# A change to a kernel

A Trainium2 kernel in Tile. Each change is traced through the code before it is run; then its result is given, and at the end why.

## The inputs

From the reference program:

~~~python
D_MODEL = 1024
BATCH = 1
SEQ = 1024
DEPTH = 1
ATTN_W = D_MODEL // 2
N_ATTN_HEADS = 8
HEAD_DIM = ATTN_W // N_ATTN_HEADS
POOL_W = D_MODEL - ATTN_W
POOL_WINDOWS = (2, 4, 8, 16)
POOL_C = POOL_W // len(POOL_WINDOWS)
IN_COLS = 3 * ATTN_W + N_ATTN_HEADS + POOL_W
D_FF = 2816
CONV_W = 3
Q_BLOCK = 128
EPS = 1e-6
kernel_name = "hybrid_fox_pool_convffn_adaln"
_drawn_inputs = setup_inputs
def setup_inputs(seed: int = 0) -> dict:
    key = jax.random.key(seed)
    ks = jax.random.split(key, 18)
    f32 = jnp.float32
    nrm = lambda k, shape, s: jax.random.normal(k, shape, f32) * s
    return {
        "x": nrm(ks[0], (BATCH, SEQ, D_MODEL), 1.0),
        "c": nrm(ks[1], (BATCH, D_MODEL), 1.0),
        "mod_w": nrm(ks[2], (DEPTH, D_MODEL, 6 * D_MODEL), 0.5 * D_MODEL ** -0.5),
        "mod_b": nrm(ks[3], (DEPTH, 6 * D_MODEL), 0.02),
        "norm1_g": 1.0 + nrm(ks[4], (DEPTH, D_MODEL), 0.02),
        "norm2_g": 1.0 + nrm(ks[5], (DEPTH, D_MODEL), 0.02),
        "w_in": nrm(ks[6], (DEPTH, D_MODEL, IN_COLS), D_MODEL ** -0.5),
        "b_f": jax.random.uniform(ks[7], (DEPTH, N_ATTN_HEADS), f32, 1.0, 6.0),
        "pool_w": nrm(ks[8], (DEPTH, len(POOL_WINDOWS), POOL_C, POOL_C), POOL_C ** -0.5),
        "pool_scale": 1.0 + nrm(ks[9], (DEPTH, POOL_W), 0.1),
        "w_out": nrm(ks[10], (DEPTH, ATTN_W + POOL_W, D_MODEL), (ATTN_W + POOL_W) ** -0.5),
        "ffn_up": nrm(ks[11], (DEPTH, D_MODEL, 2 * D_FF), D_MODEL ** -0.5),
        "ffn_conv_w": nrm(ks[12], (DEPTH, CONV_W, 2 * D_FF), CONV_W ** -0.5),
        "ffn_conv_b": nrm(ks[13], (DEPTH, 2 * D_FF), 0.02),
        "ffn_down": nrm(ks[14], (DEPTH, D_FF, D_MODEL), D_FF ** -0.5),
        "final_g": 1.0 + nrm(ks[15], (D_MODEL,), 0.02),
    }
def setup_inputs(seed=0):
    import zlib
    import numpy as np
    out = dict(_drawn_inputs(seed))
    spreads = {}
    factors = {'norm1_g': 8.0, 'norm2_g': 8.0, 'pool_scale': 3.004, 'ffn_conv_b': 8.0, 'final_g': 2.855}
    for name, (base, spread) in spreads.items():
        noise = np.random.default_rng([zlib.crc32(name.encode()), seed]).standard_normal(out[name].shape)
        drawn = base * np.exp(spread * noise) if base else spread * noise
        out[name] = __import__('jax').numpy.asarray(drawn.astype(out[name].dtype))
    for name, factor in factors.items():
        out[name] = (out[name] * factor).astype(out[name].dtype)
    return out
~~~

## The kernel

This version passes the check below. Parts that the changes do not touch are left out, as marked.

~~~python
from contextlib import ExitStack
import concourse.bass as bass
import concourse.tile as tile
from concourse import mybir
from concourse.masks import make_identity
from concourse._compat import with_exitstack
F32 = mybir.dt.float32
R = mybir.dt.float32r
BF16 = mybir.dt.bfloat16
AF = mybir.ActivationFunctionType
ALU = mybir.AluOpType
S = 1024
D = 1024
NH = 8
DH = 64
AW = 512
DFF = 2816
NF = DFF // 128
KT = D // 128
TT = S // 128
# ... lines 21 to 26 stand in the diff
LOJ = 7
SPLIT_AT = 27
WO_AT = 28
WOL = {22: 0, 24: 1, 26: 2, 27: 3}
@with_exitstack
def kernel_body(
    ctx: ExitStack,
    tc: tile.TileContext,
    x, c, mod_w, mod_b, norm1_g, norm2_g, w_in, b_f, pool_w, pool_scale,
    w_out, ffn_up, ffn_conv_w, ffn_conv_b, ffn_down, final_g, out,
):
    nc = tc.nc
    x = x[0]
    out = out[0]
    mod_w, mod_b, w_in, w_out = mod_w[0], mod_b[0], w_in[0], w_out[0]
    ffn_up, ffn_conv_w, ffn_conv_b, ffn_down = ffn_up[0], ffn_conv_w[0], ffn_conv_b[0], ffn_down[0]
    norm1_g, norm2_g, pool_w, pool_scale, b_f = norm1_g[0], norm2_g[0], pool_w[0], pool_scale[0], b_f[0]
    cp = ctx.enter_context(tc.tile_pool(name="cp", bufs=1))
    sb = ctx.enter_context(tc.tile_pool(name="sb", bufs=1))
# ... lines 46 to 49 left out
        return sb.tile(shape, dt, tag=tag, name=name, bufs=bufs)
    def Tv(name, shape=(128, 1024), dt=R):
        return T("v", list(shape), dt, name, 8)
    def Tqk(name, shape=(128, 1024), dt=R):
        return T("qk", list(shape), dt, name, 9)
    def Tp(name, shape=(128, 1024), dt=F32):
        return T("p", list(shape), dt, name, 5)
    def Tpt(name, shape=(128, 512), dt=R):
        return T("pt", list(shape), dt, name, 4)
    def Tfb(name):
        return T("fb", [128, 1024], F32, name, 2)
    def Tmx(name, shape=(128, 1024), dt=F32):
        return T("mx", list(shape), dt, name, 8)
    def Twr(name, shape=(128, 512), dt=F32):
        return T("wr", list(shape), dt, name, 3)
    def Tw(name, shape=(128, 512)):
        return T("w", list(shape), R, name, 6)
    def Ts(name, w, dt=F32):
        return T("sm", [128, 8], dt, name, 16)[:, 0:w]
    def S2(name):
        return ps["b"].tile([128, 1024], F32, tag="s2", name=name, bufs=2)
    def B1(name):
        if "b" in ps:
            return ps["b"].tile([128, 512], F32, tag="b1", name=name, bufs=4)
        return ps["a"].tile([128, 512], F32, tag="a1", name=name, bufs=8)
    def f(ap):
        return ap.bitcast(F32)
    mm = nc.tensor.matmul
# ... lines 78 to 90 left out
    ET = mybir.EngineType
    order = ExitStack()
    order.enter_context(tc.manual_schedule(engines={ET.PE}))
    startup = ExitStack()
    startup.enter_context(tc.manual_schedule(engines={ET.DVE, ET.Activation, ET.Pool}))
    loads = ExitStack()
    loads.enter_context(tc.manual_schedule(engines={ET.SP}))
# ... lines 98 to 101 left out
    HIb = sb.tile([128, KT, S], R, tag="hi", name="HIb", bufs=1)
    LOb = sb.tile([128, KT, S], R, tag="lo", name="LOb", bufs=1)
    HI = [HIb[:, k, :] for k in range(KT)]
    LO = [LOb[:, k, :] for k in range(KT)]
    xt = {}
    def load_x(t):
        xt[t] = Tmx(f"x{t}")
        nc.sync.dma_start(out=xt[t], in_=x[t * 128:(t + 1) * 128, :])
    UCOL = 3 * AW + NH
    su_cols = [0, AW, UCOL + 384]
    su_raw = {}
    su_w = [(Tv(f"suh{i}", (128, KT, 128)), Tv(f"sul{i}", (128, KT, 128))) for i in range(3)]
    def su_load(i, hf):
        raw = su_raw[i, hf] = Twr(f"sur{i}", (128, 4, 128))
        nc.sync.dma_start(out=raw, in_=w_in[hf * 512:(hf + 1) * 512, su_cols[i]:su_cols[i] + 128]
                          .rearrange("(k p) c -> p k c", p=128))
    def su_split(i, hf, eng):
        raw = su_raw[i, hf]
        h, l = su_w[i]
        h, l = h[:, hf * 4:hf * 4 + 4, :], l[:, hf * 4:hf * 4 + 4, :]
        nc.scalar.copy(out=h, in_=raw)
        eng.tensor_sub(out=l, in0=raw, in1=f(h))
    modv = mod_w.rearrange("(k p) (g j b) -> g j p k b", p=128, g=6, b=128)
    mst = {}
    def load_mod_d(j):
        st = []
        for hf in range(2):
            m = (Tqk if j < 4 else Tmx)("mst", (128, 4, 2, 128), F32)
            for g in range(2):
                nc.sync.dma_start(out=m[:, :, g, :], in_=modv[g, j][:, hf * 4:hf * 4 + 4, :])
            st.append(m)
        mst[j] = st
    wv_raw = {}
    wf_raw = cp.tile([128, KT, 8], F32, name="wf_raw")
    def load_wv(vh):
        r = []
        for hf in range(2):
            m = Tp("wvr", (128, 4, 256))
            nc.sync.dma_start(out=m, in_=w_in[hf * 512:(hf + 1) * 512, 2 * AW + vh * 256:2 * AW + vh * 256 + 256]
                              .rearrange("(k p) c -> p k c", p=128))
            r.append(m)
# ... lines 143 to 150 left out
    def warm(n):
        w = B1("warm")
        for _ in range(n):
            mm(w[:, 0:128], lhsT=identb, rhs=identb, start=True, stop=True)
    warm(WARM[0])
    colA = cp.tile([128, 64], F32, name="colA")
    pa = B1("pa")
# ... lines 158 to 164 left out
    ce = Ts("ce", 8)
    nc.scalar.activation(out=ce, in_=c_col, func=AF.Exp, scale=-1.0)
# ... lines 167 to 170 left out
    nc.vector.scalar_tensor_tensor(out=nb, in0=nb, scalar=1.0, in1=n1_col, op0=ALU.add, op1=ALU.mult)
    def rstd_a(ss, name, w=1):
        a = Ts(name + "a", w)
        y = Ts(name + "y", w)
        nc.vector.tensor_scalar(out=a, in0=ss, scalar1=1.0 / D, scalar2=EPS, op0=ALU.mult, op1=ALU.add)
        nc.scalar.activation(out=y, in_=a, func=AF.Sqrt)
        return a, y
    def rstd_b(a, y, name, w=1):
        t = Ts(name + "t", w)
        nc.vector.reciprocal(out=y, in_=y)
        nc.vector.tensor_mul(out=t, in0=y, in1=y)
        nc.vector.scalar_tensor_tensor(out=t, in0=t, scalar=-0.5, in1=a, op0=ALU.mult, op1=ALU.mult)
        nc.vector.scalar_tensor_tensor(out=y, in0=t, scalar=1.5, in1=y, op0=ALU.add, op1=ALU.mult)
# ... lines 184 to 188 left out
    def norm_sq(t):
        if t % 2 == 0:
            sst[t // 2] = Ts("ss", 2)
        junk = Tfb("junk")
        nc.scalar.activation(out=junk, in_=xt[t], func=AF.Square, accum_out=sst[t // 2][:, t % 2:t % 2 + 1])
    def norm_scale(t):
        a, y = rs[t // 2]
        rstd_b(a, y, "n1", 2)
        nc.vector.tensor_scalar(out=xt[t], in0=xt[t], scalar1=y[:, 0:1], scalar2=None, op0=ALU.mult)
        nc.gpsimd.tensor_scalar(out=xt[t + 1], in0=xt[t + 1], scalar1=y[:, 1:2], scalar2=1.0,
                                op0=ALU.mult, op1=ALU.mult)
    def norm_T(t, gs=range(4)):
        for g in gs:
            tp = nps[t, g] = B1("tp")
# ... lines 203 to 206 left out
    def norm_evac(t, g):
        for j in (2 * g, 2 * g + 1):
            if j not in xT:
                xT[j] = (Tp if j < 5 else Tv if j < 7 else Tqk)(f"xT{j}", (128, 1024), F32)
# ... lines 211 to 219 left out
    def mod_pe(j):
        pm = pms[j] = B1("pm")
        for g in range(2):
            for k in range(NV, KT):
                mm(pm[:, 0:2], lhsT=mst[j][1][:, k % 4, g, :], rhs=cact[:, k, 1 - g:3 - g],
                   start=g == 0 and k == NV, stop=False)
    def mod_dve(j, k0=0, k1=KT):
        if k0 == 0:
            accs[j] = Ts2("accd")
        acc = accs[j]
        for k in range(k0, k1):
            m = mst[j][k // 4][:, k % 4]
            if k == 0:
                nc.vector.tensor_scalar(out=acc, in0=m, scalar1=cact[:, 0, 1:2], scalar2=None, op0=ALU.mult)
            else:
                nc.vector.scalar_tensor_tensor(out=acc, in0=m, scalar=cact[:, k, 1:2], in1=acc,
                                               op0=ALU.mult, op1=ALU.add)
    def mod_end(j):
        fresh = j not in pms
        pm = B1("pm") if fresh else pms[j]
        for g in range(2):
            mm(pm[:, 0:2], lhsT=accs[j][:, g, :], rhs=one_z[:, 1 - g:3 - g], start=fresh and g == 0, stop=g == 1)
        nc.scalar.activation(out=A1[:, j:j + 1], in_=pm[:, 1:2], func=AF.Identity, scale=n1_col[:, j:j + 1],
                             bias=nb[:, j:j + 1])
        nc.scalar.activation(out=H1[:, j:j + 1], in_=pm[:, 0:1], func=AF.Identity, bias=mb_col[:, j:j + 1])
    def Ts2(name):
        return Tpt(name, (128, 2, 128), F32)
    def make_hT(j, ch, eng):
        sl = slice(ch * 512, (ch + 1) * 512)
        raw = xT[j][:, sl]
        t = (Tpt if j < 5 else Twr if ch == 0 else Tmx)("hf", (128, 512), F32)
        nc.scalar.activation(out=HI[j][:, sl], in_=raw, func=AF.Identity, scale=A1[:, j:j + 1], bias=H1[:, j:j + 1])
        nc.scalar.activation(out=t, in_=raw, func=AF.Identity, scale=A1[:, j:j + 1], bias=H1[:, j:j + 1])
        eng.tensor_sub(out=LO[j][:, sl], in0=t, in1=f(HI[j][:, sl]))
    def su_mm(j, ch, parts=(0, 1, 2)):
        if j == 0 and 0 in parts:
            su_ps.update({(i, ch): B1(f"psu{i}{ch}") for i in range(3)})
        for n in parts:
            w, act = ((0, HI), (0, LO), (1, HI))[n]
            for i in range(3):
                mm(su_ps[i, ch], lhsT=su_w[i][w][:, j, :], rhs=act[j][:, ch * 512:(ch + 1) * 512],
                   start=j == 0 and n == 0, stop=j == KT - 1 and n == 2)
    su_ps = {}
    su_dst = [lambda ch, i=i: su_ps[i, ch] for i in range(3)]
    dm = Ts("dm", 1)
    nc.scalar.activation(out=dm, in_=ones[:, 0:1], func=AF.Sqrt)
    def wv_gen(vh, r):
        n, g = (264, 3) if vh == 0 else (256, 4)
        mk = Tqk if vh == 0 else Tmx
        for k0 in range(0, KT, g):
            k1 = min(k0 + g, KT)
            h, l = mk("wvh", (128, g, n), R), mk("wvl", (128, g, n), R)
            for a in range(k0, k1):
                r.append((h[:, a - k0, :], l[:, a - k0, :]))
            a = k0
            while a < k1:
                b = min(k1, (a // 4 + 1) * 4)
                raw = wv_raw[vh][a // 4][:, a % 4:a % 4 + b - a, :]
                hh, ll = h[:, a - k0:b - k0, 0:256], l[:, a - k0:b - k0, 0:256]
                nc.scalar.copy(out=hh, in_=raw)
                nc.gpsimd.tensor_sub(out=ll, in0=raw, in1=f(hh))
                a = b
            if vh == 0:
                rf = wf_raw[:, k0:k1, :]
                hh, ll = h[:, 0:k1 - k0, 256:264], l[:, 0:k1 - k0, 256:264]
                nc.scalar.copy(out=hh, in_=rf)
                nc.vector.tensor_sub(out=ll, in0=rf, in1=f(hh))
            yield
    def make_wv(vh):
        r = []
        for _ in wv_gen(vh, r):
            pass
        return r
    rs = {}
    def norm_pair(t):
        rs[t // 2] = rstd_a(sst[t // 2], "n1", 2)
# ... lines 296 to 346 left out
    for j in range(4, KT):
        load_mod_d(j)
    load_wv(0)
    nc.sync.dma_start(out=wf_raw, in_=w_in[:, 3 * AW:3 * AW + 8].rearrange("(k p) c -> p k c", p=128))
    w0 = []
    w0g = wv_gen(0, w0)
    for j in range(KT):
        if j > 0:
            su_mm(j, 0, (0,))
        if j + 1 < KT:
            mod_end(j + 1)
            if j + 2 < KT:
# ... lines 359 to 361 left out
        if j + 1 < KT:
# ... lines 363 to 365 left out
        for i in {1: (0, 1), 2: (2,)}.get(j, ()):
            su_split(i, 1, nc.gpsimd)
        if j == 6:
            next(w0g, 0)
        su_mm(j, 1)
    next(w0g, 0)
# ... lines 372 to 381 left out
    pb = B1("pb")
    nc.tensor.transpose(pb[:, 0:100], rowsB[0:100, :], ident[0:100, 0:100])
    nc.tensor.transpose(pb[:, 100:188], rowsC[0:88, :], ident[0:88, 0:88])
    nc.vector.tensor_copy(out=colB, in_=pb[:, 0:188])
    n2_col, psc_col, cb_col = colB[:, 0:8], colB[:, 8:12], colB[:, 12:56]
    cw_col = [colB[:, 56 + 44 * w:56 + 44 * (w + 1)] for w in range(3)]
    bfb = cp.tile([128, NH], F32, name="bfb")
    nc.sync.dma_start(out=bfb, in_=b_f.partition_broadcast(128))
    invc = cp.tile([128, 16], F32, name="invc")
    for i in range(16):
# ... lines 392 to 437 stand in the diff
        elif g == 4:
            nc.vector.scalar_tensor_tensor(out=A2, in0=pmc, scalar=1.0, in1=mb_col[:, 32:40],
                                           op0=ALU.add, op1=ALU.add)
            nc.vector.tensor_mul(out=A2, in0=A2, in1=n2_col)
        else:
            col = Ts("gcol", 8)
            nc.vector.tensor_add(out=col, in0=pmc, in1=mb_col[:, 8 * g:8 * g + 8])
            yield
# ... lines 446 to 451 stand in the diff
    def wsplit(src, c0, hf):
        raw = Twr("wraw", (128, 4, 128))
        nc.sync.dma_start(out=raw, in_=src[hf * 512:(hf + 1) * 512, c0:c0 + 128].rearrange("(k p) c -> p k c", p=128))
        h, l = Tw("wh", (128, 4, 128)), Tw("wl", (128, 4, 128))
        nc.scalar.copy(out=h, in_=raw)
        nc.gpsimd.tensor_sub(out=l, in0=raw, in1=f(h))
        return h, l
    def unit_gen(src, c0, name, res):
        t = [B1(name), B1(name)]
        yield from unit_steps(src, c0, lambda ch: t[ch])
        res(lambda ch: t[ch])
        yield
    def unit_steps(src, c0, dst):
        for hf in range(2):
            h, l = wsplit(src, c0, hf)
            for k in range(4):
                kk = hf * 4 + k
                for ch in range(2):
                    for w, act, p0, p1 in ((h, HI, True, False), (h, LO, False, False), (l, HI, False, True)):
                        mm(dst(ch), lhsT=w[:, k, :], rhs=act[kk][:, ch * 512:(ch + 1) * 512],
                           start=kk == 0 and p0, stop=kk == KT - 1 and p1)
                        if (kk, ch) != (KT - 1, 1) or not p1:
                            yield
    def unit(src, c0, name):
        s = S2(name)
# ... lines 477 to 521 stand in the diff
        n = 264 if vh == 0 else 256
        for t in range(TT):
            if t % 4 == 0:
                for p in (2 * vh, 2 * vh + 1):
                    vt[p, t // 4] = Tv(f"vt{p}", (128, 4, 2, 128))
            pv = B1("psv")
            for k in range(KT):
                h, l = w[k]
                ts_ = slice(t * 128, (t + 1) * 128)
                mm(pv[:, 0:n], lhsT=HI[k][:, ts_], rhs=h, start=k == 0, stop=False)
                mm(pv[:, 0:n], lhsT=HI[k][:, ts_], rhs=l, start=False, stop=False)
                mm(pv[:, 0:n], lhsT=LO[k][:, ts_], rhs=h, start=False, stop=k == KT - 1)
            for i, p in enumerate((2 * vh, 2 * vh + 1)):
                v = vt[p, t // 4]
                src = pv[:, i * 128:(i + 1) * 128].rearrange("p (a b) -> p a b", b=64)
                nc.scalar.copy(out=v[:, t % 4, :, 0:64], in_=src)
                nc.vector.tensor_sub(out=v[:, t % 4, :, 64:128], in0=src, in1=f(v[:, t % 4, :, 0:64]))
            if vh == 0:
                nc.vector.tensor_add(out=fl[:, t, :], in0=pv[:, 256:264], in1=bfb)
            yield
    def chain(*gens):
        for g in gens:
            yield from g
    def take(gen, n):
        for _ in range(n):
            if next(gen, 1) == 1:
                return
    modg = chain(*(mod_vec_gen(g) for g in (2, 3, 4, 5)))
# ... lines 550 to 565 stand in the diff
    nc.vector.scalar_tensor_tensor(out=e_, in0=fl, scalar=-1.0, in1=fl, op0=ALU.mult, op1=ALU.min)
    nc.scalar.activation(out=e_, in_=e_, func=AF.Exp)
    nc.vector.tensor_scalar_add(u_, e_, 1.0)
    nc.scalar.activation(out=l_, in_=u_, func=AF.Ln)
    nc.vector.scalar_tensor_tensor(out=e_, in0=u_, scalar=-1.0, in1=e_, op0=ALU.add, op1=ALU.subtract)
    nc.vector.reciprocal(out=u_, in_=u_)
    nc.vector.tensor_mul(out=e_, in0=e_, in1=u_)
    nc.vector.tensor_sub(out=l_, in0=l_, in1=e_)
    for _ in range(3):
        take(v1, 1)
        take(modg, 1)
    lf = cp.tile([128, TT, NH], F32, name="lf")
    nc.vector.scalar_tensor_tensor(out=lf, in0=fl, scalar=0.0, in1=l_, op0=ALU.min, op1=ALU.subtract)
    pf = B1("pf")
    lf2 = lf.rearrange("p a b -> p (a b)")
    mm(pf[:, 0:64], lhsT=tri, rhs=lf2, start=True, stop=True)
    mm(pf[:, 64:128], lhsT=ones, rhs=lf2, start=True, stop=True)
    Fc = cp.tile([128, TT, NH], F32, name="Fc")
    run_ = Tpt("frun", (128, TT, NH), F32)
    nc.vector.tensor_copy(out=run_, in_=pf[:, 64:128].rearrange("p (a b) -> p a b", b=NH))
    for t in range(1, TT - 1):
        nc.vector.tensor_add(out=run_[:, t, :], in0=run_[:, t, :], in1=run_[:, t - 1, :])
    nc.vector.tensor_copy(out=Fc[:, 0, :], in_=pf[:, 0:8])
    nc.vector.tensor_add(out=Fc[:, 1:8, :], in0=pf[:, 8:64].rearrange("p (a b) -> p a b", b=NH), in1=run_[:, 0:7, :])
# ... lines 590 to 596 stand in the diff
    nc.vector.tensor_copy(out=FT, in_=pft[0:64, 0:128])
    fd = dr.tile([TT, NH, 128], F32, name="fd")
    nc.sync.dma_start(out=fd.rearrange("a b c -> (a b) c"), in_=FT)
    class Item:
        def __init__(self, h, ch):
            self.h, self.ch = h, ch
            self.p, self.hb = h // 2, h % 2
        def begin(self):
            h, p, ch = self.h, self.p, self.ch
            self.P = []
            if ch == 0:
                if self.hb == 0:
                    mixed[p] = Tmx(f"mix{p}")
                Fb = Tfb("Fb")
                nc.sync.dma_start(out=Fb.rearrange("p (a b) -> p a b", b=128),
                                  in_=fd[:, h, :].partition_broadcast(128))
# ... lines 613 to 619 stand in the diff
            pt = Tp("P")
            mns = []
            for n0 in range(0, L, 512):
                n1 = min(n0 + 512, L)
# ... lines 624 to 630 stand in the diff
                nc.vector.tensor_tensor_reduce(out=pt[:, n0:n1], in0=s[:, 0:n], in1=Fb[:, n0:n1], scale=1.0,
                                               scalar=3.0e38, op0=ALU.add, op1=ALU.min, accum_out=mn)
                mns.append(mn)
# ... lines 634 to 645 stand in the diff
            for kb in range(2):
                k0 = (2 * kp + kb) * 128
                if diag and kb == 1:
                    nc.tensor.transpose(tp[:, 256:384], P[1][:, k0:k0 + 128], ident)
                else:
                    for i in range(2):
                        o = kb * 256 + i * 128
                        nc.tensor.transpose(tp[:, o:o + 128], P[i][:, k0:k0 + 128], ident)
            W = 384 if diag else 512
            ph, pl = Tpt("ph"), Tpt("pl")
            nc.scalar.copy(out=ph[:, 0:W], in_=tp[:, 0:W])
            nc.vector.tensor_sub(out=pl[:, 0:W], in0=tp[:, 0:W], in1=f(ph[:, 0:W]))
            return ph, pl
        def values(self, kp, pp, lo):
            x_ = pp[lo]
            diag = kp == self.ch
            cc = self.ch % 2
            if cc == 0 and kp == 0 and not lo:
                pvs[self.h, self.ch // 2] = B1("pv")
            pv = pvs[self.h, self.ch // 2]
            for kb in range(2):
                b = 2 * kp + kb
                V = vt[self.p, b // 4][:, b % 4, self.hb, :]
                if diag and kb == 1:
                    o = pv[:, cc * 256 + 128:cc * 256 + 256]
                    sl = slice(256, 384)
                else:
# ... lines 673 to 723 stand in the diff
        po = pos[dh, t] = B1("po")
        for n, k in enumerate(KORD):
            h, l = wo[dh, k]
            mm(po, lhsT=HI[k][:, ts_], rhs=h, start=n == 0, stop=False)
            yield
            mm(po, lhsT=HI[k][:, ts_], rhs=l, start=False, stop=False)
            yield
            mm(po, lhsT=LO[k][:, ts_], rhs=h, start=False, stop=n == KT - 1)
            yield
    wog = [wo_gen(0, t) for t in range(4)]
    def wo_fill():
        for m in (15, 3, 3):
            for g in wog:
                for _ in range(m):
# ... lines 738 to 757 stand in the diff
            def fill(w):
                nonlocal q, npos
                m = min(q, -(-q * w // npos))
                take(src, m)
# ... lines 762 to 793 stand in the diff
    hns = {}
    def wo_finish(dh, t):
        ds_ = slice(dh * 512, (dh + 1) * 512)
        if dh == 0:
            x1.append(Tqk(f"x1{t}", (128, 1024), F32))
            nc.sync.dma_start(out=x1[t], in_=x[t * 128:(t + 1) * 128, :])
        tmp = Tpt("ot", (128, 512), F32)
        nc.vector.tensor_mul(out=tmp, in0=pos[dh, t], in1=g1b[:, ds_])
        nc.vector.tensor_add(out=x1[t][:, ds_], in0=x1[t][:, ds_], in1=tmp)
        if dh == 1:
            xn = Tp("xn")
            ss = Ts("ss2", 1)
            nc.scalar.activation(out=xn, in_=x1[t], func=AF.Square, accum_out=ss)
            y = rstd_of(ss, "n2")
            nc.vector.tensor_scalar(out=xn, in0=x1[t], scalar1=y, scalar2=None, op0=ALU.mult)
            hns[t] = xn
    def make_h2T(t):
        ts_ = slice(t * 128, (t + 1) * 128)
        xn = hns[t]
        hn = Tp("hn")
        for g in range(2):
            tp = B1("tp2")
# ... lines 816 to 818 left out
            for q in range(4):
                j = g * 4 + q
                o, i_ = hn[:, j * 128:(j + 1) * 128], tp[:, q * 128:(q + 1) * 128]
                if g == 0:
                    nc.scalar.activation(out=o, in_=i_, func=AF.Identity, scale=A2[:, j:j + 1], bias=H2[:, j:j + 1])
                else:
                    nc.vector.tensor_scalar(out=o, in0=i_, scalar1=A2[:, j:j + 1], scalar2=H2[:, j:j + 1],
                                            op0=ALU.mult, op1=ALU.add)
        hv = hn.rearrange("p (a b) -> p a b", b=128)
        nc.scalar.copy(out=HIb[:, :, ts_], in_=hv)
        eng = nc.gpsimd if t < 6 else nc.vector
        eng.tensor_sub(out=LOb[:, :, ts_], in0=hv, in1=f(HIb[:, :, ts_]))
    for t in range(4):
        take(wog[t], 3)
        wo_finish(0, t)
    take(wo_gen(0, 4), 99)
    wo_finish(0, 4)
    load_wo(1, 0, Tmx)
    ps_ctx.close()
    ps["b"] = ctx.enter_context(tc.tile_pool(name="psb", bufs=1, space=bass.MemoryType.PSUM))
    for t in range(5, TT):
        take(wo_gen(0, t), 99)
        wo_finish(0, t)
        load_wo(1, t - 4, Tmx if t < 7 else Tv)
    for t in range(TT):
        take(wo_gen(1, t), 99)
# ... lines 845 to 851 left out
    def conv(s, jj, name):
        t = Tp(name)
        nc.scalar.activation(out=t, in_=s, func=AF.Identity, scale=cw_col[2][:, jj:jj + 1], bias=cb_col[:, jj:jj + 1])
        for sh, w in ((1, 1), (2, 0)):
            nc.vector.scalar_tensor_tensor(out=t[:, sh:S], in0=s[:, 0:S - sh], scalar=cw_col[w][:, jj:jj + 1],
                                           in1=t[:, sh:S], op0=ALU.mult, op1=ALU.add)
        return t
    act = {}
    def up(j):
# ... lines 861 to 871 left out
        ah, al = Tmx("ah", dt=R), Tmx("al", dt=R)
        nc.scalar.copy(out=ah, in_=tv)
        nc.vector.tensor_sub(out=al, in0=tv, in1=f(ah))
        act[j] = (ah, al)
    def up_first():
        s = [S2("sg"), S2("sv")]
        w = []
        for g in range(2):
            h, l = Tv("w0h", (128, KT, 128)), Tv("w0l", (128, KT, 128))
            for hf in range(2):
                raw = Twr("wraw", (128, 4, 128))
                nc.sync.dma_start(out=raw, in_=ffn_up[hf * 512:(hf + 1) * 512, g * DFF:g * DFF + 128]
                                  .rearrange("(k p) c -> p k c", p=128))
                ks = slice(hf * 4, hf * 4 + 4)
                nc.scalar.copy(out=h[:, ks, :], in_=raw)
                nc.gpsimd.tensor_sub(out=l[:, ks, :], in0=raw, in1=f(h[:, ks, :]))
            w.append((h, l))
        for ch in range(2):
            sl = slice(ch * 512, (ch + 1) * 512)
            for g in range(2):
                h, l = w[g]
                for k in range(KT):
                    for ww, a_, first, last in ((h, HI, True, False), (h, LO, False, False), (l, HI, False, True)):
                        mm(s[g][:, sl], lhsT=ww[:, k, :], rhs=a_[k][:, sl],
                           start=k == 0 and first, stop=k == KT - 1 and last)
# ... lines 897 to 900 left out
    def load_wd(j):
        h, l = Tv("wdh"), Tv("wdl")
        for dh in range(2):
            ds_ = slice(dh * 512, (dh + 1) * 512)
            raw = Twr("wdr")
            nc.sync.dma_start(out=raw, in_=ffn_down[j * 128:(j + 1) * 128, ds_])
            nc.gpsimd.tensor_mul(out=raw, in0=raw, in1=g2b[:, ds_])
            nc.scalar.copy(out=h[:, ds_], in_=raw)
            nc.gpsimd.tensor_sub(out=l[:, ds_], in0=raw, in1=f(h[:, ds_]))
        wd[j] = (h, l)
    fin = {}
    def down(js, tiles, last=False):
        for t in tiles:
            ts_ = slice(t * 128, (t + 1) * 128)
            for dh in range(2):
                ds_ = slice(dh * 512, (dh + 1) * 512)
                pd = B1("pd")
                for n, j in enumerate(js):
                    ah, al = act[j]
                    h, l = wd[j]
                    mm(pd, lhsT=ah[:, ts_], rhs=h[:, ds_], start=n == 0, stop=False)
                    mm(pd, lhsT=ah[:, ts_], rhs=l[:, ds_], start=False, stop=False)
                    mm(pd, lhsT=al[:, ts_], rhs=h[:, ds_], start=False, stop=n == len(js) - 1)
                nc.vector.tensor_add(out=x1[t][:, ds_], in0=x1[t][:, ds_], in1=pd)
                if last:
                    if dh == 0:
                        o = Tp("ofin")
                        ss = Ts("ss3", 2)
                        fin[t] = (o, ss)
                    nc.scalar.activation(out=o[:, ds_], in_=x1[t][:, ds_], func=AF.Square,
                                         accum_out=ss[:, dh:dh + 1])
            if last and t > 0:
                finish(t - 1)
    def finish(t):
        o, ss = fin[t]
        st = Ts("st3", 1)
        nc.vector.tensor_add(out=st, in0=ss[:, 0:1], in1=ss[:, 1:2])
        y = rstd_of(st, "n3")
        for dh in range(2):
            ds_ = slice(dh * 512, (dh + 1) * 512)
            nc.vector.scalar_tensor_tensor(out=o[:, ds_], in0=x1[t][:, ds_], scalar=y, in1=fgb[:, ds_],
                                           op0=ALU.mult, op1=ALU.mult)
            nc.sync.dma_start(out=out[t * 128:(t + 1) * 128, ds_], in_=o[:, ds_])
    G = 2
    groups = [list(range(a, a + G)) for a in range(0, NF, G)]
    for n, js in enumerate(groups):
# ... lines 947 to 955 left out
    finish(TT - 1)
_INS = ['x', 'c', 'mod_w', 'mod_b', 'norm1_g', 'norm2_g', 'w_in', 'b_f', 'pool_w', 'pool_scale', 'w_out',
        'ffn_up', 'ffn_conv_w', 'ffn_conv_b', 'ffn_down', 'final_g']
_OUTS = [((1, S, D), 'float32')]
def kernel(**inputs):
# ... lines 961 to 963 left out
    from concourse import mybir as _mybir
    from concourse.bass_utils import run_bass_kernel_spmd as _run
    nc = _bacc.Bacc("TRN2", target_bir_lowering=False, num_devices=1, dynamic_dma_scratch_size=1024)
    arrays, args = {}, []
    for name in _INS:
        a = _np.ascontiguousarray(inputs[name])
        arrays[f"in_{name}_dram"] = a
        args.append(nc.dram_tensor(f"in_{name}_dram", a.shape, _mybir.dt.from_np(a.dtype), kind="ExternalInput").ap())
    for i, (shape, dtype) in enumerate(_OUTS):
        dt = _mybir.dt.from_np(_np.dtype(dtype))
        args.append(nc.dram_tensor(f"out_{i}_dram", shape, dt, kind="ExternalOutput").ap())
# ... lines 975 to 979 left out
~~~

## The check

Each version is built for the chip and then run in the instruction-level simulator with its race detector on. The run must end, and the outputs must be finite and agree with the reference within bounds. A version can fail by a data race, a semaphore race, a deadlock, NaN or inf, wrong values, a read of memory that it has not written, or a refusal by the build. The simulator fills memory that was never written with NaN and refuses most reads of bytes that still belong to an earlier tile. Tile gives a tile its slot at its first write; tiles of one tag take their slots in the order in which the code first writes them, while other ready work may be reordered; a deadlock over slots is found when the kernel is built.

## Change 1, to the kernel above

~~~diff
--- before.py
+++ after.py
@@ -21,6 +21,9 @@
 EPS = 1e-6
 BIG = 1e30
 WINS = (2, 4, 8, 16)
+ZORD = ('q1', 'k1', 'q2', 'k2', 'u2', 'q3', 'k3', 'u1', 'u0')
+NB = (1, 1)
+ENG = {mybir.EngineType.DVE, mybir.EngineType.Activation}
 QUOTA = [3 * q for q in [5, 6, 7, 9, 5] + [3, 5, 6, 2, 3, 5, 6, 2] * 2 + [5, 7, 9, 5, 6, 7, 9] + [5, 6, 8, 9]]
 WARM = (16, 80, 15, 15, 10)
 NV = 6
@@ -392,46 +395,62 @@
         nc.gpsimd.memset(invc[:, i:i + 1], 1.0 / (i + 1))
     mixed = {}
     qk = {}
-    def evac_q(p, psq):
+    def evac_q_gen(p, psq):
         qs = [Tqk(f"qa{p}"), Tqk(f"qb{p}")]
+        lo = Tqk(f"ql{p}")
         for ch in range(2):
             sl = slice(ch * 512, (ch + 1) * 512)
-            for q, a, b in ((qs[0], 0, 64), (qs[1], 64, 0)):
-                src = psq(ch)[a:a + 64, :]
-                nc.scalar.activation(out=q[a:a + 64, sl], in_=src, func=AF.Copy, scale=-0.125)
-                nc.vector.scalar_tensor_tensor(out=q[b:b + 64, sl], in0=src, scalar=-0.125,
-                                               in1=f(q[a:a + 64, sl]), op0=ALU.mult, op1=ALU.subtract)
-        qk[p] = qs
-    def evac_k(p, psk):
-        r = [Tqk(f"k{n}{p}") for n in range(4)]
+            nc.scalar.activation(out=qs[0][:, sl], in_=psq(ch), func=AF.Copy, scale=-0.125)
+        yield
         for ch in range(2):
             sl = slice(ch * 512, (ch + 1) * 512)
-            for i, (a, b) in enumerate(((0, 64), (64, 0))):
-                kh, kl = r[2 * i], r[2 * i + 1]
-                src = psk(ch)[a:a + 64, :]
-                nc.scalar.copy(out=kh[a:a + 64, sl], in_=src)
-                nc.vector.tensor_sub(out=kl[a:a + 64, sl], in0=src, in1=f(kh[a:a + 64, sl]))
-        for i, (a, b) in enumerate(((0, 64), (64, 0))):
-            for kk in r[2 * i:2 * i + 2]:
-                nc.sync.dma_start(out=f(kk[b:b + 64, :]), in_=f(kk[a:a + 64, :]))
-        qk[p] += r
+            nc.vector.scalar_tensor_tensor(out=lo[:, sl], in0=psq(ch), scalar=-0.125, in1=f(qs[0][:, sl]),
+                                           op0=ALU.mult, op1=ALU.subtract)
+        nc.sync.dma_start(out=f(qs[1][64:128, :]), in_=f(qs[0][64:128, :]))
+        nc.sync.dma_start(out=f(qs[1][0:64, :]), in_=f(lo[64:128, :]))
+        nc.sync.dma_start(out=f(qs[0][64:128, :]), in_=f(lo[0:64, :]))
+        qk[p] = qs
+        yield
+    def evac_k_gen(p, psk):
+        k0, k1, kl = [Tqk(f"k{n}{p}") for n in range(3)]
+        for ch in range(2):
+            sl = slice(ch * 512, (ch + 1) * 512)
+            nc.scalar.copy(out=k0[:, sl], in_=psk(ch))
+        yield
+        for ch in range(2):
+            sl = slice(ch * 512, (ch + 1) * 512)
+            nc.vector.tensor_sub(out=kl[:, sl], in0=psk(ch), in1=f(k0[:, sl]))
+        nc.sync.dma_start(out=f(k1[64:128, :]), in_=f(k0[64:128, :]))
+        nc.sync.dma_start(out=f(k1[0:64, :]), in_=f(k0[64:128, :]))
+        nc.sync.dma_start(out=f(k0[64:128, :]), in_=f(k0[0:64, :]))
+        qk[p] += [k0, k1, kl]
+        yield
     md = dr.tile([2, D], F32, name="md")
     A2 = cp.tile([128, 8], F32, name="A2")
     H2 = cp.tile([128, 8], F32, name="H2")
     def mod_vec_gen(g):
         acc = Tmx("macc")
+        rows = []
         for k in range(KT):
-            m = Tmx("mrow")
-            nc.sync.dma_start(out=m, in_=mod_w[k * 128:(k + 1) * 128, g * D:(g + 1) * D])
+            while len(rows) < min(k + 2, KT):
+                m = Tmx("mrow")
+                r = len(rows) * 128
+                nc.sync.dma_start(out=m, in_=mod_w[r:r + 128, g * D:(g + 1) * D])
+                rows.append(m)
+            if k == 0:
+                yield
+            m = rows[k]
             if k == 0:
                 nc.vector.tensor_scalar(out=acc, in0=m, scalar1=cact[:, 0, 1:2], scalar2=None, op0=ALU.mult)
             else:
                 nc.vector.scalar_tensor_tensor(out=acc, in0=m, scalar=cact[:, k, 1:2], in1=acc,
                                                op0=ALU.mult, op1=ALU.add)
             yield
+        yield
         pm = B1("pmv")
         for j in range(KT):
             mm(pm[:, 2 * j:2 * j + 2], lhsT=acc[:, j * 128:(j + 1) * 128], rhs=ones[:, 0:2], start=True, stop=True)
+        yield
         pmc = pm[:, 0:16].rearrange("p (j two) -> p j two", two=2)[:, :, 0]
         if g == 3:
             nc.vector.tensor_add(out=H2, in0=pmc, in1=mb_col[:, 24:32])
@@ -446,6 +465,7 @@
             pg = B1("pg")
             nc.tensor.transpose(pg[0:8, 0:128], col, ident)
             gr = Tpt("gr", (8, 128), F32)
+            yield
             nc.vector.tensor_copy(out=gr, in_=pg[0:8, 0:128])
             nc.sync.dma_start(out=md[0 if g == 2 else 1, :].rearrange("(a b) -> a b", b=128), in_=gr)
         yield
@@ -477,45 +497,48 @@
         for _ in unit_steps(src, c0, lambda ch: s[:, ch * 512:(ch + 1) * 512]):
             pass
         return s
-    def pool_group(g, us, mk):
+    def pool_gen(g, us):
         w = WINS[g]
         u = Tmx(f"mix{4 + g}")
+        mixed[4 + g] = u
         for ch in range(2):
             nc.scalar.copy(out=u[:, ch * 512:(ch + 1) * 512], in_=us(ch))
+        raw = Twr("pwr", (128, 128))
+        nc.sync.dma_start(out=raw, in_=pool_w[g])
+        yield
         cur = u
         sh = 1
         while sh < w:
-            nx = mk("pw", dt=F32)
+            nx = Tqk("pw", dt=F32)
             nc.gpsimd.tensor_add(out=nx[:, sh:S], in0=cur[:, sh:S], in1=cur[:, 0:S - sh])
-            nc.vector.tensor_copy(out=nx[:, 0:sh], in_=cur[:, 0:sh])
+            nc.gpsimd.tensor_copy(out=nx[:, 0:sh], in_=cur[:, 0:sh])
             cur = nx
             sh *= 2
-        nc.vector.tensor_mul(out=cur[:, 0:w - 1], in0=cur[:, 0:w - 1], in1=invc[:, 0:w - 1])
-        nc.vector.tensor_sub(out=cur[:, 0:w - 1], in0=cur[:, 0:w - 1], in1=u[:, 0:w - 1])
+            yield
+        whl = Twr("pwh", (128, 256), R)
+        wh, wl = whl[:, 0:128], whl[:, 128:256]
+        nc.scalar.copy(out=wh, in_=raw)
+        nc.gpsimd.tensor_sub(out=wl, in0=raw, in1=f(wh))
+        nc.gpsimd.tensor_mul(out=cur[:, 0:w - 1], in0=cur[:, 0:w - 1], in1=invc[:, 0:w - 1])
+        nc.gpsimd.tensor_sub(out=cur[:, 0:w - 1], in0=cur[:, 0:w - 1], in1=u[:, 0:w - 1])
+        yield
         nc.vector.scalar_tensor_tensor(out=cur[:, w - 1:S], in0=cur[:, w - 1:S], scalar=1.0 / w, in1=u[:, w - 1:S],
                                        op0=ALU.mult, op1=ALU.subtract)
-        raw = Twr("pwr", (128, 128))
-        nc.sync.dma_start(out=raw, in_=pool_w[g])
-        wh, wl = Tw("pwh", (128, 128)), Tw("pwl", (128, 128))
-        nc.scalar.copy(out=wh, in_=raw)
-        nc.vector.tensor_sub(out=wl, in0=raw, in1=f(wh))
-        d = []
-        def split():
-            dh, dl = Tqk("dh"), Tqk("dl")
-            nc.scalar.copy(out=dh, in_=cur)
-            nc.vector.tensor_sub(out=dl, in0=cur, in1=f(dh))
-            d.extend((dh, dl))
-        def finish():
-            dh, dl = d
-            for ch in range(2):
-                sl = slice(ch * 512, (ch + 1) * 512)
-                pp = B1("pp")
-                mm(pp, lhsT=wh, rhs=dh[:, sl], start=True, stop=False)
-                mm(pp, lhsT=wh, rhs=dl[:, sl], start=False, stop=False)
-                mm(pp, lhsT=wl, rhs=dh[:, sl], start=False, stop=True)
-                nc.scalar.activation(out=u[:, sl], in_=pp, func=AF.Copy, scale=psc_col[:, g:g + 1])
-        mixed[4 + g] = u
-        return split, finish
+        yield
+        dh, dl = Tqk("dh"), Tqk("dl")
+        nc.scalar.copy(out=dh, in_=cur)
+        yield
+        nc.vector.tensor_sub(out=dl, in0=cur, in1=f(dh))
+        yield
+        for ch in range(2):
+            sl = slice(ch * 512, (ch + 1) * 512)
+            pp = B1("pp")
+            mm(pp, lhsT=wh, rhs=dh[:, sl], start=True, stop=False)
+            mm(pp, lhsT=wh, rhs=dl[:, sl], start=False, stop=False)
+            mm(pp, lhsT=wl, rhs=dh[:, sl], start=False, stop=True)
+            yield
+            nc.scalar.activation(out=u[:, sl], in_=pp, func=AF.Copy, scale=psc_col[:, g:g + 1])
+            yield
     vt = {}
     fl = cp.tile([128, TT, NH], F32, name="fl")
     def v_gen(vh, w):
@@ -550,16 +573,17 @@
     next(w0g, 0)
     next(w0g, 0)
     load_wv(1)
-    evac_q(0, su_dst[0])
+    take(evac_q_gen(0, su_dst[0]), 9)
     v0 = v_gen(0, w0)
     for _ in range(TT):
         take(v0, 1)
         take(modg, 1)
     take(v0, 1)
-    evac_k(0, su_dst[1])
+    take(evac_k_gen(0, su_dst[1]), 9)
     w1 = make_wv(1)
     v1 = v_gen(1, w1)
-    pool3 = pool_group(3, su_dst[2], Tqk)
+    pool3 = pool_gen(3, su_dst[2])
+    take(pool3, 5)
     def t64(name):
         return Tpt(name, (128, TT, NH), F32)
     e_, u_, l_ = t64("lfe"), t64("lfu"), t64("lfl")
@@ -590,7 +614,6 @@
     for _ in range(2):
         take(v1, 1)
         take(modg, 1)
-    pool3[0]()
     pft = B1("pft")
     nc.tensor.transpose(pft[0:64, 0:128], Fc.rearrange("p a b -> p (a b)"), ident)
     FT = Tpt("FT", (64, 128), F32)
@@ -613,7 +636,8 @@
                 fbs[h] = Fb
         def scores(self, b):
             i = 2 * self.ch + b
-            Q, Kh, Kl = qk[self.p][self.hb], qk[self.p][2 + 2 * self.hb], qk[self.p][3 + 2 * self.hb]
+            Q, Kh, Kl = qk[self.p][self.hb], qk[self.p][2 + self.hb], qk[self.p][4]
+            hs = slice(self.hb * 64, self.hb * 64 + 64)
             Fb = fbs[self.h]
             L = (i + 1) * 128
             q = Q[:, i * 128:(i + 1) * 128]
@@ -624,7 +648,7 @@
                 n = n1 - n0
                 s = B1("s")
                 mm(s[:, 0:n], lhsT=q, rhs=Kh[:, n0:n1], start=True, stop=False)
-                mm(s[:, 0:n], lhsT=q, rhs=Kl[:, n0:n1], start=False, stop=n1 < L)
+                mm(s[:, 0:n], lhsT=q[hs, :], rhs=Kl[hs, n0:n1], start=False, stop=n1 < L)
                 if n1 == L:
                     mm(s[:, n - 128:n], lhsT=identb, rhs=maskb, start=False, stop=True)
                 mn = Ts("mn", 1)
@@ -634,12 +658,18 @@
             if len(mns) > 1:
                 mn = Ts("mn", 1)
                 nc.vector.tensor_tensor(out=mn, in0=mns[0], in1=mns[1], op=ALU.min)
-            rs, ri = Ts("rs", 1), Ts("ri", 1)
-            nc.scalar.activation(out=pt[:, 0:L], in_=pt[:, 0:L], func=AF.Exp, scale=-1.0, bias=mn, accum_out=rs)
+            self.P.append((pt[:, 0:L], mn))
+        def exp(self, b):
+            pt, mn = self.P[b]
+            rs = Ts("rs", 1)
+            nc.scalar.activation(out=pt, in_=pt, func=AF.Exp, scale=-1.0, bias=mn, accum_out=rs)
+            self.P[b] = pt, rs
+        def norm(self, b):
+            pt, rs = self.P[b]
+            ri = Ts("ri", 1)
             nc.vector.reciprocal(out=ri, in_=rs)
-            nc.gpsimd.tensor_scalar(out=pt[:, 0:L], in0=pt[:, 0:L], scalar1=ri, scalar2=1.0,
-                                    op0=ALU.mult, op1=ALU.mult)
-            self.P.append(pt)
+            nc.gpsimd.tensor_scalar(out=pt, in0=pt, scalar1=ri, scalar2=1.0, op0=ALU.mult, op1=ALU.mult)
+            self.P[b] = pt
         def trans(self, kp):
             P, diag = self.P, kp == self.ch
             tp = B1("tpp")
@@ -673,51 +703,108 @@
                     o = pv[:, cc * 256:cc * 256 + 256]
                     sl = slice(kb * 256, kb * 256 + 256)
                 mm(o, lhsT=V, rhs=x_[:, sl], start=b == 0 and not lo, stop=bool(lo and diag and kb == 1))
-            if diag and cc == 1 and lo:
+        def out_gen(self):
+            if self.ch % 2:
                 half = self.ch // 2
+                pv = pvs[self.h, half]
                 tv = Tpt("tv", (64, 512), F32)
                 nc.scalar.copy(out=tv, in_=pv[64:128, :])
+                yield
                 nc.vector.tensor_add(out=mixed[self.p][self.hb * 64:self.hb * 64 + 64, half * 512:(half + 1) * 512],
                                      in0=pv[0:64, :], in1=tv)
+                yield
     fbs, pvs = {}, {}
     take(v1, 99)
     items = [Item(h, ch) for h in range(NH) for ch in range(4)]
     NI = len(items)
-    later = {}
-    now = [0]
-    def at(n, fn):
-        later.setdefault(min(n, NI - 1), []).append(fn)
-    def pool_at(pg, g):
-        n = now[0] + (1 if g == 0 else 2)
-        at(n, pg[0])
-        at(n + 1, pg[1])
+    urgent, lazy = [], []
+    def bg(nu, nl):
+        for tasks, n in ((urgent, nu), (lazy, nl)):
+            while tasks and n > 0:
+                if next(tasks[0], 1) == 1:
+                    tasks.pop(0)
+                else:
+                    n -= 1
+    units = []
+    for n in ZORD:
+        p = int(n[1])
+        c0 = {"q": p * 128, "k": AW + p * 128, "u": UCOL + p * 128}[n[0]]
+        units.append((n, p, c0))
+    wready = []
+    def w_gen(c0, hf):
+        raw = Twr("wraw", (128, 4, 128))
+        nc.sync.dma_start(out=raw, in_=w_in[hf * 512:(hf + 1) * 512, c0:c0 + 128]
+                          .rearrange("(k p) c -> p k c", p=128))
+        yield
+        h, l = Tw("wh", (128, 4, 128)), Tw("wl", (128, 4, 128))
+        nc.scalar.copy(out=h, in_=raw)
+        nc.gpsimd.tensor_sub(out=l, in0=raw, in1=f(h))
+        wready.append((h, l))
+        yield
+    HORD = (1, 0)
+    def w_next():
+        for n, p, c0 in units:
+            for hf in HORD:
+                yield w_gen(c0, hf)
+    w_it = w_next()
+    def w_push():
+        g = next(w_it, None)
+        if g:
+            next(g)
+            urgent.append(g)
     def z_fill():
-        for p in range(1, 4):
-            yield from unit_gen(w_in, p * 128, "zq", lambda s: evac_q(p, s))
-            yield from unit_gen(w_in, AW + p * 128, "zk", lambda s: evac_k(p, s))
-        for g in (2, 1, 0):
-            yield from unit_gen(w_in, UCOL + g * 128, "zu",
-                                lambda s: pool_at(pool_group(g, s, Tqk), g))
+        for n, p, c0 in units:
+            t = [B1("z"), B1("z")]
+            for i, hf in enumerate(HORD):
+                w_push()
+                while not wready:
+                    print("WLATE", n)
+                    assert urgent
+                    bg(1, 0)
+                h, l = wready.pop(0)
+                for m in range(4):
+                    k = 3 - m if hf == 1 else m
+                    kk = hf * 4 + k
+                    for ch in range(2):
+                        for w, act, p0, p1 in ((h, HI, True, False), (h, LO, False, False), (l, HI, False, True)):
+                            mm(t[ch], lhsT=w[:, k, :], rhs=act[kk][:, ch * 512:(ch + 1) * 512],
+                               start=i == 0 and m == 0 and p0, stop=i == 1 and m == 3 and p1)
+                            if not (i == 1 and m == 3 and ch == 1 and p1):
+                                yield
+            dst = lambda ch, t=t: t[ch]
+            if n[0] == "u":
+                g = pool_gen(p, dst)
+                next(g)
+                lazy.insert(0, g)
+            else:
+                urgent.insert(0, (evac_q_gen if n[0] == "q" else evac_k_gen)(p, dst))
+            yield
     filler = z_fill()
     quota = QUOTA
-    def split_mixed(m, chs=(0, 1)):
+    def split_gen(m, chs=(0, 1)):
         for ch in chs:
             sl = slice(ch * 512, (ch + 1) * 512)
             nc.scalar.copy(out=HI[m][:, sl], in_=mixed[m][:, sl])
+            yield
             nc.vector.tensor_sub(out=LO[m][:, sl], in0=mixed[m][:, sl], in1=f(HI[m][:, sl]))
+        yield
     KORD = (7, 0, 1, 2, 6, 5, 4, 3)
     wo = {}
     def load_wo(dh, n, mk):
+        take(load_wo_gen(dh, n, mk), 9)
+    def load_wo_gen(dh, n, mk):
         ds_ = slice(dh * 512, (dh + 1) * 512)
         h2_, l2_ = mk("woh", (128, 2, 512), R), mk("wol", (128, 2, 512), R)
         for i in range(2):
             k = KORD[2 * n + i]
             raw = Twr("wor")
             nc.sync.dma_start(out=raw, in_=w_out[k * 128:(k + 1) * 128, ds_])
+            yield
             h, l = h2_[:, i, :], l2_[:, i, :]
             nc.scalar.copy(out=h, in_=raw)
             nc.gpsimd.tensor_sub(out=l, in0=raw, in1=f(h))
             wo[dh, k] = (h, l)
+            yield
     pos = {}
     def wo_gen(dh, t):
         ts_ = slice(t * 128, (t + 1) * 128)
@@ -738,20 +825,28 @@
                     next(g)
                     yield
     wofill = wo_fill()
-    at(1, pool3[1])
     def attention():
+        for _ in range(2):
+            w_push()
+        bg(9, 0)
+        lazy.extend((pool3, modg))
         for n in range(2):
             items[n].begin()
-            items[n].scores(0)
-            items[n].scores(1)
+            for b in range(2):
+                items[n].scores(b)
+            for b in range(2):
+                items[n].exp(b)
+            for b in range(2):
+                items[n].norm(b)
+        late = []
         for n, it in enumerate(items):
-            now[0] = n
             nx = items[n + 2] if n + 2 < NI else None
             if n == SPLIT_AT:
                 take(filler, 999)
-                at(NI - 2, lambda: split_mixed(3, (0,)))
+                bg(9, 0)
                 for k in KORD[:-1]:
-                    at(n + (0 if k not in (5, 4) else 1 if k == 5 else 2), lambda k=k: split_mixed(k))
+                    lazy.append(split_gen(k))
+                lazy.append(split_gen(3, (0,)))
             src = filler if n < WO_AT else wofill
             q = quota[n]
             npos = 3 + 3 * it.ch
@@ -762,32 +857,64 @@
                 q -= m
                 npos -= w
             if nx:
+                while len(qk.get(nx.p, ())) < 5:
+                    if not urgent:
+                        print("LATE", n)
+                        take(filler, 3)
+                    bg(1, 0)
                 nx.begin()
                 nx.scores(0)
             pp = it.trans(0)
+            for g in late:
+                take(g, 1)
+            if nx:
+                nx.exp(0)
+            bg(*NB)
             for kp in range(1, it.ch + 1):
                 p2 = it.trans(kp)
+                if kp == 1:
+                    for g in late:
+                        take(g, 9)
+                    late = []
+                    if nx:
+                        nx.norm(0)
                 fill(2)
                 it.values(kp - 1, pp, 0)
                 fill(1)
                 it.values(kp - 1, pp, 1)
                 pp = p2
+                bg(*NB)
             if nx:
                 nx.scores(1)
+                if it.ch == 0:
+                    for g in late:
+                        take(g, 9)
+                    late = []
+                    nx.norm(0)
+                nx.exp(1)
+            for g in late:
+                take(g, 9)
+            late = []
             fill(2)
             it.values(it.ch, pp, 0)
             fill(1)
             it.values(it.ch, pp, 1)
-            if n < 26:
-                take(modg, 1)
-            for fn in later.pop(n, []):
-                fn()
+            if nx:
+                late.append(norm_gen(nx))
+            late.append(it.out_gen())
             if n in WOL:
-                load_wo(0, WOL[n], Tv if WOL[n] < 3 else Tmx)
-    attention()
+                urgent.append(load_wo_gen(0, WOL[n], Tv if WOL[n] < 3 else Tmx))
+        for g in late:
+            take(g, 9)
+        bg(99, 99)
+    def norm_gen(it):
+        it.norm(1)
+        yield
+    with tc.manual_schedule(engines=ENG):
+        attention()
     take(wofill, 999)
     take(modg, 99)
-    split_mixed(3, (1,))
+    take(split_gen(3, (1,)), 9)
     g1b = Tfb("g1b")
     nc.sync.dma_start(out=g1b, in_=md[0, :].partition_broadcast(128))
     x1 = []
~~~

### Trace

1. The hunks, in order.
 - Constants: `ZORD`, `NB = (1, 1)`, `ENG` (DVE and Activation).
 - `evac_q_gen`, `evac_k_gen`: tag `qk` (9 slots), five kept tiles per pair plus a passing `ql`; halves are moved by DMA.
 - `mod_vec_gen`: two `mrow` in flight, tag `mx` (8), and more yields.
 - `pool_gen`: tags `mx`, `wr` (3), `qk`; the small copies move to gpsimd.
 - Setup: `take(evac_..., 9)`, `take(pool3, 5)`.
 - `scores`: the `Kl` product over 64 rows; `exp`, `norm` and `out_gen` split off.
 - `bg`, `w_gen`, `z_fill`: tags `wr`, `w` (6), `a1` banks.
 - `split_gen`, `load_wo_gen`: now generators, tags `mx`, `v`, `wr`.
 - `attention`: calls `bg(*NB)`, under `manual_schedule(engines=ENG)`.

2. Is the new Q/K layout right? `qs[1][64:128]` and `qs[1][0:64]` get high and low of the odd head. `qs[0][64:128]` is read by the first DMA before the third overwrites it with `lo[0:64]`. `k0` and `k1` hold the high part twice. The full product gives (qh+ql)·kh, and `q[hs, :]` with `Kl[hs, n0:n1]` adds qh·kl, both operands starting at partition 0 or 64. The order of dependent DMAs comes from Tile's dependency tracking. Closed.

3. Are the operands legal? `lo` takes one PSUM input (`psq(ch)`) and one SBUF input. Every gpsimd operation in `pool_gen` has SBUF operands (`cur`, `u`, `invc`, `raw`, `wh`), so the Trainium skill's PSUM page, which bars GpSimd from PSUM, is respected. Closed.

4. Does `qk` overflow 9? At `evac_q_gen(0)` there are six `wvh`/`wvl` plus qa, qb, ql = 9. At q1 (filler step 48, n=2), head 0's scores are over (item 3's were issued at n=1), so pair 0 keeps 3, pool3 at most 3 (cur, dh, dl), q1 adds 3: 9. At k1 (after n=4): 3 + 2 + 3 = 8. At k2 (after n=12), pair 1 keeps 3, so 3 + 5 = 8. Closed at these places.

5. Are Q and K in time? Units take 48 filler steps. Quotas sum to 96 for n=0..4, 96 for n=5..12 and 96 for n=13..20. Pair 1 is complete in n=5 (needed at 6), pair 2 in n=13 (needed at 14). Pair 3 needs step 336, but n=22 begins at 288 + 15 = 303. The `while len(qk.get(nx.p, ())) < 5` loop then pulls `take(filler, 3)` until k3 is there. It only prints and continues. Filler totals become about 336 + 21 + 27 = 384 after n=23 (u1 done), 399, 417, and 432 in n=26 (u0 done).

6. PSUM `a1`, 8 banks: current z 2, z awaiting evacuation 2, pv 1 (`late` drains before the next pv starts), pmv 1, pp 1, and one of s/tpp: 8. Closed.

7. How many lazy steps are owed? `bg` charges one per yield, and a pop is free.
 - `pool3`: 1+4+1+1+1+1+4 = 13 yields, 5 taken, 8 left.
 - `modg`: g=2 and g=5 have 14 each (1+8+1+1+1+1+1), g=3 and g=4 have 12 each: 52. Taken before attention: 8+3+2 = 13. Left 39.
 - u2 (w=8): 12 yields less the first `next(g)`, 11. u1: 10. u0: 9.
 Before any split the debt is 8+39+11+10+9 = 77.

8. How many are paid? `bg(*NB)` runs once after `trans(0)` and once per kp ≥ 1, so ch+1 times: 10 per head. Other calls inside the items are `bg(1, 0)` or `bg(9, 0)`, with no lazy step. Through n=23: 60; n=24: 61; n=25: 63; n=26: 66; n=27: 70; n=28: 71; n=29: 73; n=30: 76; n=31: 80. The splits are appended at n=27 behind the remaining 11, so the first `split_gen(7)` step is number 78, in n=31.

9. Is `mx` free for macc and mrow before that? g=5 reaches its `pm` near lazy step 54, in n=22. The mixes then are 7, 6, 0, 1, 2: 5+3 = 8. mix5 comes at the end of n=23, after macc is dead. Closed, tightly.

10. When does `load_wo_gen(0, 3, Tmx)` first write? `WOL` has 27: 3, and `urgent.append(load_wo_gen(...))` runs at the end of n=27. The load from n=26 was drained by `bg(9, 0)` at the start of n=27. At n=28 the only bg does the `wor` DMA. At the first bg of n=29 comes `nc.scalar.copy(out=h, in_=raw)`, the first write of `woh`, tag `mx`.

11. Which `mx` tiles are live there? mix0, mix1, mix2 and mix3 (mix3 first written by item 25's `out_gen`, in n=26), plus mix4, 5, 6 and 7 (u0 is finished by `take(filler, 999)` at the latest). Each is still read by a later `split_gen`: `nc.scalar.copy(out=HI[m]...)`, then the DVE subtract. The passing code ran splits of five chunks at the end of n=27 before `load_wo`; here none has run. Eight live tiles fill eight slots and `woh` needs a ninth.

12. Can a split overtake? Attention is traced under `tc.manual_schedule(engines=ENG)` with Activation included, so ACT keeps code order. The `woh` copy stands before every split's `scalar.copy`. No mix is released until its split's ACT copies have run, and those stand behind the copy waiting for a slot. That is a cycle, on every schedule.

13. A second fault: at n=28 `fill(2)` takes ceil(15·2/3) = 10 steps of `wofill`, covering k = 7, 0, 1 and part of 2. No `HI[k]` has been replaced by `split_gen`, so the matmuls read the old normalised activations. The filler has ended and nothing orders the split earlier. Even without the lazy backlog only five split steps would precede it. That would give finite wrong values.

14. `wr`: pool3's `whl` is written at n=0 with no wraw pending, so two of three slots are used. `w`: the current pair plus two ready pairs is 6. No failure follows from these.

15. Ranking: the slot cycle on `mx` at n=29 (step 12) is certain and is found while the kernel is built. The stale `HI` reads (step 13) are equally certain but would show only in a completed run. The forecast is a deadlock over slots, with wrong values behind it.

Verdict before the run: it deadlocks (chance of passing: 4 in 100).

### Result

The version deadlocked.

~~~text
DeadlockException: Deadlock detected!
Tile g2b_5268 (needed by I-5269, InstDMACopy from kernel.py::976) is waiting for a slot of tag 'fb' of pool 'sb' (bufs=2); all of that tag's slots are held by Fb_4054, g1b_4616.
Tile woh_4277 (needed by I-4354, InstTensorCopy from kernel.py::804) is waiting for a slot of tag 'mx' of pool 'sb' (bufs=8); all of that tag's slots are held by mix0_1538, mix1_2151, mix2_2875, mix3_3648, mix4_4130, mix5_3874, mix6_3144, mix7_1223.
Tile wor_4682 (needed by I-4683, InstDMACopy from kernel.py::801) is waiting for a slot of tag 'wr' of pool 'sb' (bufs=3); all of that tag's slots are held by pwh_4020, wor_4279, wor_4382.
If the tiles on a line above must be live at the same time, raise bufs= for their tag or give some of them another tag.
  line 1102, in kernel: with _tile.TileContext(nc, schedule_with_timeline_sim=True) as tc:
~~~

## Trying a fix

Steps 10 to 13 found it: `woh_4277` at I-4354 is the copy that needs a ninth `mx` slot beside `mix0_1538` to `mix7_1223`; the `wr` and `fb` lines stand behind it. Seven splits must precede both that copy and `wofill`; mix3's waits for item 29's output.

~~~diff
--- before.py
+++ after.py
@@ -847,5 +847,4 @@
                 for k in KORD[:-1]:
                     lazy.append(split_gen(k))
-                lazy.append(split_gen(3, (0,)))
             src = filler if n < WO_AT else wofill
             q = quota[n]
@@ -903,4 +902,8 @@
                 late.append(norm_gen(nx))
             late.append(it.out_gen())
+            if n == SPLIT_AT:
+                bg(0, 99)
+            if n == NI - 2:
+                lazy.append(split_gen(3, (0,)))
             if n in WOL:
                 urgent.append(load_wo_gen(0, WOL[n], Tv if WOL[n] < 3 else Tmx))
~~~

At the end of n=27 about 9 pool steps and 21 split steps remain, within 99. Seven `mx` slots come free before `woh` is written, and every `HI[k]` that `wofill` reads is replaced. Half 0 of mix3 is split after item 29's `out_gen`. `modg` should be finished by n=23, so no `macc` is wanted in the drain. The risk is a fault in the never-completed tail, such as `a1` banks or later values. Chance of passing: 82 in 100.

The patched version passed the check.

The check passed; the patched version was not run on a chip. The patch cures the fault, splits before `wofill` included. It gives up spreading the work over n=28 to 31. "Seven splits must precede both" is too strong: `woh` and `wol` need two slots, and splits 5 and 4 could be queued later. "Seven `mx` slots come free before `woh` is written" holds only as code order: the seven splits stand ahead of the `woh` copy, but that copy waits for just one free slot. Moving mix3's split was not tested alone.

## Why change 1 failed

The rule is code order on a manually scheduled engine plus a slot taken at first write: an engine's write waiting for a slot holds back the later reads on that engine that would free one. It comes from the code and the stated check. The kernel before the change called its first splits directly ahead of `load_wo`, so the reads that free the slots stood before the write in code order.

On a chip. The build stops while the instructions are being ordered, so no program exists and nothing reaches a chip.

The trace in hindsight. Steps 10 to 13 decided it, and the message confirms the eight holders and the waiting copy. Step 8 counts every `bg` call as a paid step ("Through n=23: 60"). Only 58 steps exist before u1, which is queued by the last `fill(1)` of n=23, so two calls are idle and 13 steps, not "the remaining 11", stand ahead at n=27. The first split stays in n=31. Step 14 tested `wr` only at n=0; its "No failure follows" left the late holders unexamined, and the message shows that tag full, likely as a consequence. No run showed the stale `HI` reads of step 13; the patched version excludes them with `bg(0, 99)` at the end of n=27.

To carry over. When work that frees slots moves from a direct call into a background queue, count the queue's steps up to the first write of the next tile of that tag, and check whether an engine in manual order places that write before the releasing reads.
